# A change to a kernel

A Trainium2 kernel in raw Bass. Each change is traced through the code before it is run; then its result is given, and at the end why.

## The inputs

From the reference program:

~~~python
D_MODEL = 1024
BATCH = 1
SEQ = 256
DEPTH = 1
HEAD_DIM = 64
N_HEADS = 4
BRANCH_W = N_HEADS * HEAD_DIM
N_BRANCH = 4
Q_BLOCK = 128
CMP_BLOCK = 32
SEL_BLOCK = 64
SEL_TOPK = 16
NSA_WINDOW = 512
SWA_WINDOW = 128
SWA_KV_HEADS = 2
RET_CHUNK = 128
RMS_EPS = 1e-6
LN_EPS = 1e-5
NEG_INF = -1e30
TINY = 1e-30
FORCED_SCORE = 1e4
IN_WIDTHS = (
    BRANCH_W, 6 * HEAD_DIM, 3 * N_HEADS, BRANCH_W,
    BRANCH_W, SWA_KV_HEADS * HEAD_DIM, SWA_KV_HEADS * HEAD_DIM, BRANCH_W,
    BRANCH_W, BRANCH_W, BRANCH_W, BRANCH_W,
    BRANCH_W, BRANCH_W, BRANCH_W, BRANCH_W,
)
IN_W = sum(IN_WIDTHS)
IN_OFFSETS = tuple(int(v) for v in np.cumsum(IN_WIDTHS)[:-1])
DEPTH_2 = 2
N_A_LAYERS = DEPTH_2 // 2
N_B_LAYERS = DEPTH_2 - N_A_LAYERS
CONV_WIDTH = 31
DIFF_HEADS = 8
DIFF_HEAD_DIM = 64
DIFF_V_DIM = 2 * DIFF_HEAD_DIM
ROT_DIM = DIFF_HEAD_DIM // 4
ROPE_THETA = 500000.0
MEM_TOKENS = 256
MEM_HEADS = 4
MEM_HEAD_DIM = D_MODEL // MEM_HEADS
SUBLN_EPS = 1e-5
def setup_inputs(seed=0):
    out = dict(first_inputs(seed))
    for name, value in second_inputs(seed + 1).items():
        if name != "x":
            out[name + "_2"] = value
    return out
def setup_inputs(seed=0):
    import zlib
    import numpy as np
    out = dict(_drawn_inputs(seed))
    spreads = {}
    factors = {'b_ada': 3.063,
     'norm_g': 3.098,
     'cmp_pos': 8.0,
     'sink': 8.0,
     'norm_mix_2': 3.468,
     'norm_mem_2': 8.0,
     'norm_ffn_2': 3.117,
     'norm_final_2': 2.963,
     'conv_b_pw1_2': 5.93,
     'conv_ln_g_2': 2.907,
     'conv_ln_b_2': 5.5,
     'conv_b_pw2_2': 3.209,
     'kv_norm_2': 4.857,
     'diff_lambda_k1_2': 4.685,
     'diff_lambda_k2_2': 5.248,
     'diff_subln_g_2': 6.195}
    for name, (base, spread) in spreads.items():
        noise = np.random.default_rng([zlib.crc32(name.encode()), seed]).standard_normal(out[name].shape)
        drawn = base * np.exp(spread * noise) if base else spread * noise
        out[name] = jnp.asarray(drawn.astype(out[name].dtype))
    for name, factor in factors.items():
        out[name] = (out[name] * factor).astype(out[name].dtype)
    return out
~~~

## The kernel

This version passes the check below. Parts that the changes do not touch are left out, as marked.

~~~python
from contextlib import ExitStack
import numpy as np
import concourse.bass as bass
from concourse import mybir
F32 = mybir.dt.float32
F32R = mybir.dt.float32r
I32 = mybir.dt.int32
ALU = mybir.AluOpType
ACT = mybir.ActivationFunctionType
AX = mybir.AxisListType
P = 128
D = 1024
S = 256
NT = S // P
KT = D // P
HD = 64
NH = 4
BW = NH * HD
CMP = 32
NC = S // CMP
TAPS = 31
# ... lines 22 to 24 left out
MHT = D // MH // P
FF = 2816
FT = FF // P
CK, CN = 4, 512
# ... lines 29 to 43 left out
FIRST = {"alibi": (0, 1024), "window": (1024, 1024), "decay": (2048, 1024), "strict": (3072, 384),
         "after": (3456, 128), "cmp_bias": (3584, 64), "cmp_mask": (3648, 64), "block": (3712, 256)}
FIRST_W = 3968
def constants():
# ... lines 48 to 59 left out
    for h in range(NH):
        bias = -slopes[h] * rel
# ... lines 62 to 71 left out
    rows = np.arange(NH * NC)[:, None] // NC
# ... lines 73 to 76 left out
def chunks(w, tiles, cols):
    view = w.rearrange("(k p) n -> p k n", p=P)
    return [([(view[:, f:min(f + CK, tiles), c:c + n], n) for c, n in cols], min(CK, tiles - f), None) for f in range(0, tiles, CK)]
def first_modulation(ada, q):
    at = [(ada.shape[1] // 3 * i + q * S, S) for i in (1, 0)]
# ... lines 82 to 87 left out
def weight_plan(w):
    plan = []
    def add(m, *blocks, tiles=KT):
        for cols in blocks:
            plan.extend(chunks(m, tiles, cols))
# ... lines 93 to 96 left out
    def even(m, tiles=KT):
        add(m, *[[(c, CN)] for c in range(0, D, CN)], tiles=tiles)
    ada, w_in = w["w_ada"][0], w["w_in"][0]
    for q in range(QUARTERS):
        plan.extend(first_modulation(ada, q) + first_weights(w_in, q))
    add(w_in, [(W_C_Q, 512)], [(W_C_V, 512)])
    gate = [chunk for n in range(2) for chunk in gate_modulation(ada, n)]
    add(w_in, [(W_B_Q, 384)], [(W_B_V, 384)])
    add(w_in, [(W_A_KV + 3 * HD, HD), (W_A_KV + 5 * HD, HD + 3 * NH + BW)], [(W_A_Q, BW + 3 * HD), (W_A_KV + 4 * HD, HD)])
    for i in ORDER:
        gates, branches = ([[(m, tiles, c)] for c in range(0, D, CN)] for m, tiles in ((w["w_merge"][0, i], KT), (w["w_br"][0, i], BW // P)))
        for group in ([gates[0] + gates[1], branches[0] + branches[1]] if i == ORDER[-1] else [gates[0] + branches[0], gates[1] + branches[1]]):
            for m, tiles, c in group:
                add(m, [(c, CN)], tiles=tiles)
            if gate:
                plan.append(gate.pop(0))
# ... lines 113 to 120 stand in the diff
    def memory_use(layer):
        even(w["mem_w_q_2"][layer])
        square(w["mem_w_o_2"][layer])
    def feed(layer):
        g, u, d = w["ffn_w_gate_2"][layer], w["ffn_w_up_2"][layer], w["ffn_w_down_2"][layer]
        for f in range(2):
            plan.extend(chunks(m, KT, [(0, CN)])[f] for m in (g, u))
        for c in range(CN, FF - CN + 1, CN):
            add(g, [(c, CN)])
            add(u, [(c, CN)])
        c = FF // CN * CN
        gv, uv = (m.rearrange("(k p) n -> p k n", p=P) for m in (g, u))
# ... lines 133 to 139 stand in the diff
    square(w["w_k_shared_2"])
    square(w["w_v_shared_2"])
    even(w["diff_w_q_2"][0])
    memory(1)
# ... lines 144 to 146 left out
    return plan
# ... lines 148 to 157 left out
        self.k, self.name, self.eng = k, name, eng
        self.n, self.met, self.last, self.chunk, self.logs, self.between, self.round = 0, {}, None, 0, False, None, 0
    def tells(self, sem, *events):
        self.n += 1
        self.last = At(self.name, self.n, sem, self.k.counted(sem, 1))
        self.mark(*events)
        return self.k.sem(sem), 1
# ... lines 165 to 169 left out
    def wait_ge(self, *events):
        if self.k.dry:
            return
        for e in events:
            at = self.k.told[e] if isinstance(e, (str, tuple)) else e
            if at is not None and self.met.get(at.line, 0) < at.n:
                self.eng.wait_ge(self.k.sem(at.sem), at.value)
                self.met[at.line] = at.n
class Ring:
    def __init__(self, name, tensors):
        self.name, self.tensors, self.at, self.keys = name, tensors, {}, []
    def take(self, key):
        if key not in self.at:
            self.at[key] = len(self.keys)
            self.keys.append(key)
        return self.of(key)
    def of(self, key):
        return self.tensors[self.at.get(key, 0) % len(self.tensors)]
    def free(self, key):
        return ("free", self.name, key)
    def before(self, key):
        i = self.at.get(key, 0) - len(self.tensors)
        return self.free(self.keys[i]) if i >= 0 else None
class Operand:
    def __init__(self, name, parts, before=None):
        self.name, (self.high, self.low, *parts), self.before = name, parts, before
        self.parts = parts[0] if parts else None
    def ready(self, chunk):
        return ("ready", self.name, chunk)
    def taken(self, chunk):
        return ("taken", self.name, chunk)
    def free(self, chunk):
        return ("taken", self.before, chunk) if self.before else None
class Kernel:
    N_RAW, N_SPLIT = 4, 3
    def __init__(self, nc, ctx, w, out):
        self.nc, self.ctx, self.w, self.out = nc, ctx, w, out
        self.told, self.sems, self.dry = {}, {}, True
        self.plan = weight_plan(w)
        self.split = [i for i, (_, _, into) in enumerate(self.plan) if into is None or into[0] == "whole"]
        self.whole_weights = {into: i for i, (_, _, into) in enumerate(self.plan) if into}
# ... lines 211 to 213 left out
        self.at = self.base
# ... lines 215 to 220 left out
    def sb(self, name, shape, dt=F32, at=None):
        n = -(-4 * int(np.prod(shape[1:])) // 32) * 32
        if at is None:
            at, self.at = self.at, self.at + n
            assert self.at <= self.limit, (name, self.at)
        return self.nc.alloc_sbuf_tensor_at(name, list(shape), dt, offset=at)
    def pair(self, name, tiles, n=S, at=None):
        step = 4 * tiles * n
# ... lines 229 to 263 left out
    def layout(self):
        w = self.w
        self.limit = self.top - 4 * FIRST_W
        self.common = self.sb("common", [P, COMMON_W])
        self.ident, self.ones, self.causal, self.invfreq, self.half = (
            self.common[:, at:at + n] for at, n in (COMMON[name] for name in ("ident", "ones", "causal", "invfreq", "half")))
        self.X, self.HN = self.sb("X", [P, NT, D]), self.sb("HN", [P, NT, D])
# ... lines 271 to 276 stand in the diff
        ops = {name: Operand(name, h, before) for before, name in zip([None, *names], names)}
        self.H_first, self.H_merged, self.H_conv, self.H_ln, self.H_kv, self.H_q, self.H_att = (
            ops[name] for name in ("first", "merged", "conv", "ln", "kv", "q", "att"))
        self.H_mem, self.H_ffn = ([ops[f"{name}{layer}"] for layer in range(2)] for name in ("mem", "ffn"))
        self.w_raw = [self.sb(f"w_raw{i}", [P, CK * CN]) for i in range(self.N_RAW)]
        self.w_first = [self.sb(f"w_first{i}", [P, CK * CN], at=self.at + 4 * CK * CN * i) for i in range(self.N_SPLIT)]
        self.w_high = [self.sb(f"w_high{i}", [P, CK * CN], F32R) for i in range(self.N_SPLIT)]
        self.w_low = [self.sb(f"w_low{i}", [P, CK * CN], F32R) for i in range(self.N_SPLIT)]
        self.vector_rows, self.vector_cols = self.sb("vector_rows", [N_VECTOR_ROWS, P]), self.sb("vector_cols", [P, N_VECTOR_ROWS])
        at, self.vcol = 0, {}
        for name, (*_, n) in VECTORS.items():
# ... lines 288 to 294 left out
        self.product = Ring("product", [bank(f"product{i}") for i in range(4)])
        self.small = Ring("small", [bank(f"small{i}") for i in range(4)])
        common_end = self.at
        self.layout_condition()
        self.at = self.after_gate
# ... lines 300 to 302 left out
        self.at = common_end
# ... lines 304 to 314 left out
        self.whole = self.HN[:, 0, :].rearrange("p (k n) -> p k n", n=S)
# ... lines 316 to 348 left out
        self.taps, self.tap_rows = self.sb("taps", [P, KT, TAPS]), self.sb("tap_rows", [TAPS, D])
        self.glu, self.diagonals = self.ring("glu", 2, [P, 2, S]), self.ring("diagonal", 4, [P, 4, P])
        self.mean_of, self.diag_root = self.sb("mean_of", [P, P]), self.sb("diag_root", [P, NT, P])
        self.variance = self.sb("ln_variance", [P, S])
        self.at = after_kv
# ... lines 354 to 356 left out
        self.at = after_kv
# ... lines 358 to 361 left out
        self.at = after_junk
# ... lines 363 to 368 left out
def weave(tasks, fill=(), limit=3, ahead=False):
    tasks, active, fill = list(tasks), [], iter(fill)
    while tasks or active:
        if ahead:
            next(fill, None)
        for task in list(active):
            if next(task, "end") == "end":
                active.remove(task)
        if tasks and len(active) < limit:
            task = tasks.pop(0)
# ... lines 379 to 382 left out
    drain(fill)
def interleave(lane, queues, fill, spread=False, ahead=False):
# ... lines 385 to 397 left out
        for tasks, limit, active in queues:
# ... lines 399 to 402 left out
    while more or any(tasks or active for tasks, _, active in queues):
# ... lines 404 to 408 left out
        else:
            drain(row)
# ... lines 411 to 414 left out
        drain(row)
def drain(gen):
    for _ in gen:
        pass
def chain(*gens):
    for g in gens:
        yield from g
def raw_of(k, i):
    return chunk_view(k, k.w_raw[k.raw_at[i] % k.N_RAW], i)
def chunk_view(k, t, i):
    pieces, nk, _ = k.plan[i]
    n = sum(n for _, n in pieces)
    return t[:, 0:nk * n].rearrange("p (k n) -> p k n", k=nk)
def act_split(k, n):
    if n < len(k.split):
        i, j = k.split[n], n % k.N_SPLIT
        k.act.wait_ge(("weights", i), ("multiplied", n - k.N_SPLIT) if n >= k.N_SPLIT else None)
        k.act.eng.activation(chunk_view(k, k.w_high[j], i), raw_of(k, i), ACT.Copy).then_inc(
            *k.act.tells("weights_high", ("weights high", i)))
def vec_split(k, n, gate=True):
    if n < len(k.split):
        i, j = k.split[n], n % k.N_SPLIT
        raw, high, low = raw_of(k, i), chunk_view(k, k.w_high[j], i), chunk_view(k, k.w_low[j], i)
        k.vec.wait_ge(("weights high", i), ("weights", i), ("multiplied", n - k.N_SPLIT) if n >= k.N_SPLIT else None)
        k.vec.eng.tensor_tensor(low, raw, high.bitcast(F32), ALU.subtract).then_inc(*k.vec.tells("weights_low", ("weights low", i)))
        if gate and i + 1 < len(k.plan) and k.plan[i + 1][2] and k.plan[i + 1][2][0] == "gate":
            vec_modulation(k, *k.plan[i + 1][2])
def vec_modulation(k, name, n, first):
    V, i = k.vec, k.whole_weights[name, n, first]
    raw, total = raw_of(k, i), modulation_sums(k, name, n)
    V.wait_ge("c silu", ("weights", i), "gate bias" if name == "gate" else None)
# ... lines 446 to 454 left out
    rows = k.gate if name == "gate" else k.gains[n // 2]
    return rows[:, n % 2 * CN:(n % 2 + 1) * CN]
def act_chunk(k):
    i = k.act.chunk
    k.act.chunk += 1
    act_split(k, i + k.N_SPLIT - 1)
def vec_chunk(k):
    i = k.vec.chunk
    k.vec.chunk += 1
    vec_split(k, i + k.N_SPLIT - 1)
def pe_block(k, key, x, tiles, items, order=None, inside={}, early={}):
    pe = k.pe
    for b in range(1 + max(i[0] for i in items)):
        k.product.take((key, b))
    if order is None:
        order = [(first, items) for first in range(0, tiles, CK)]
    else:
        order = [(first, [i for i in items if i[0] in mine]) for first, mine in order]
    started = set()
    for step, (first, part) in enumerate(order):
        i = pe.chunk
        high, low = (chunk_view(k, t[i % k.N_SPLIT], k.split[i]) for t in (k.w_high, k.w_low))
        pe.wait_ge(("weights low", k.split[i]), x.ready(first // CK))
        n = 0
        for b, off, t, col, w in part:
            bank = k.product.of((key, b))
            if b not in started:
                pe.wait_ge(k.product.before((key, b)))
            for j, kt in enumerate(range(first, min(first + CK, tiles))):
                for xs, ws in ((x.low, high), (x.high, low), (x.high, high)):
                    if t is None:
                        a, r, wide = ws[:, j, col:col + P], xs[:, kt, :], S
                    else:
                        a, r, wide = xs[:, kt, t * P:(t + 1) * P], ws[:, j, col:col + w], w
                    mm = pe.eng.matmul(bank[:, off:off + wide], a, r, start=b not in started, stop=True, skip_group_check=True)
                    started.add(b)
                    n += 1
                    if (step, n) in early:
                        mm.then_inc(*pe.tells("products", early[step, n]))
                    if (step, n) in inside:
                        inside[step, n]()
                if pe.between and (t is not None or j % 2):
                    next(pe.between, None)
        pe.chunk += 1
        mm.then_inc(*pe.tells("products", ("products", key, step), ("products", key), ("multiplied", i), x.taken(first // CK)))
        yield step
# ... lines 501 to 503 left out
def pe_apart(k, key, ring, x):
# ... lines 505 to 507 left out
    for step, first in enumerate(range(0, KT, CK)):
        i = pe.chunk
        pe.chunk += 1
        high, low = (chunk_view(k, t[i % k.N_SPLIT], k.split[i]) for t in (k.w_high, k.w_low))
# ... lines 512 to 525 left out
def pe_columns(k, key, x, tiles, inside={}, early={}):
    return pe_block(k, key, x, tiles, tokens(), None, inside, early)
def pe_square(k, key, x, inside={}):
    return pe_block(k, key, x, KT, [(2 * n + t, 0, t, 0, CN) for n in range(2) for t in range(NT)],
                    [(first, (2 * n, 2 * n + 1)) for first in range(0, KT, CK) for n in range(2)], inside)
def pe_turn(k, key, src, cols, *ready):
    bank = k.small.take(key)
    k.pe.wait_ge(*ready, k.small.before(key))
    for i, c in enumerate(cols):
        tr = k.pe.eng.transpose(bank[:, i * P:(i + 1) * P], src[:, c:c + P], k.ident)
    tr.then_inc(*k.pe.tells("turned", ("turned", key)))
def turned_views(k, key, x, tile0, t, n=CK):
    at = slice(tile0, tile0 + n)
    hi, lo = (v[:, at, t * P:(t + 1) * P] for v in (x.high, x.low))
    return hi, lo, k.small.of(key)[:, 0:P * n].rearrange("p (k n) -> p k n", n=P)
def act_turn(k, key, x, tile0, t, n=CK, scale=1.0):
    hi, _, ps = turned_views(k, key, x, tile0, t, n)
    k.act.wait_ge(x.free(tile0 // CK), ("turned", key))
    k.act.eng.activation(hi, ps, ACT.Copy, scale=scale).then_inc(*k.act.tells("operand_high", ("operand high", key)))
def vec_turn(k, key, x, tile0, t, n=CK, scale=None):
    hi, lo, ps = turned_views(k, key, x, tile0, t, n)
    k.vec.wait_ge(x.free(tile0 // CK), ("turned", key), ("operand high", key))
    if scale is None:
        low = k.vec.eng.tensor_tensor(lo, ps, hi.bitcast(F32), ALU.subtract)
    else:
        low = k.vec.eng.scalar_tensor_tensor(lo, ps, scale, hi.bitcast(F32), ALU.mult, ALU.subtract)
    low.then_inc(*k.vec.tells("operand_low", x.ready(tile0 // CK), k.small.free(key)))
def pool_row(k, sem, dst, vector, *events):
    k.pool.eng.dma_start(dst, vector.rearrange("(a n) -> a n", a=1).broadcast_to((P, vector.shape[0]))).then_inc(*k.landed(sem, *events))
def pool_inverse_root(k, key, sums, width, eps, ready, scale=1.0):
# ... lines 556 to 564 left out
class Norm:
    def __init__(self, k, name, x=None, of=None):
        self.k, self.name, self.x, self.of = k, name, x, of or name
    def views(self, n, t):
        at = slice(n * CN, (n + 1) * CN)
        return self.k.X[:, t, at], self.k.HN[:, t, at], self.k.gains[0][:, at]
    def act(self, n, t):
        x, A, k = self.views(n, t)[0], self.k.act, self.k
# ... lines 573 to 589 left out
    def pe_turn(self, n, b):
        k, key = self.k, (self.name, n, b)
        bank = k.small.take(key)
        k.pe.wait_ge(("x", self.of, n, 0), ("x", self.of, n, 1), k.small.before(key))
        for j in range(2):
            c = (CK * n + 2 * b + j) * P
            for t in range(NT):
                tr = k.pe.eng.transpose(bank[:, j * S + t * P:j * S + (t + 1) * P], k.X[:, t, c:c + P], k.ident)
# ... lines 598 to 604 left out
    def act_turn(self, n):
        A = self.k.act
        for b in range(2):
            key = (self.name, n, b)
            A.wait_ge(self.x.free(n), ("turned", key))
            for hi, _, ps, gain in self.turned(n, b):
                A.eng.activation(hi, ps, ACT.Copy, scale=gain).then_inc(*A.tells("operand_high", ("operand high", key)))
# ... lines 612 to 614 left out
    def vec_turn(self, n):
        V = self.k.vec
        for b in range(2):
            key = (self.name, n, b)
            V.wait_ge(self.x.free(n), ("turned", key), ("operand high", key))
            for hi, lo, ps, gain in self.turned(n, b):
                V.eng.scalar_tensor_tensor(lo, ps, gain, hi.bitcast(F32), ALU.mult, ALU.subtract).then_inc(
                    *V.tells("operand_low", self.x.ready(n), self.k.small.free(key)))
WIDE_PLACES, NARROW_PLACES = (9, 13), (16, 24)
def pe_add_to_x(k, key, x, norm, inside={}):
    for _ in pe_square(k, key, x, {**inside, **norm.pe_behind(3, 0, WIDE_PLACES)}):
        yield
def act_add_to_x(k, norm):
    for step in range(4):
# ... lines 629 to 634 left out
    for step in range(4):
# ... lines 636 to 644 left out
def vec_add(k, bank, done, norm, n, t, scale=None, *ready):
    V, x, ps = k.vec, k.X[:, t, n * CN:(n + 1) * CN], k.product.of(bank)[:, :]
    V.wait_ge(done, *ready)
    if scale is None:
        add = V.eng.tensor_tensor(x, x, ps, ALU.add)
    else:
        add = V.eng.scalar_tensor_tensor(x, ps, scale, x, ALU.mult, ALU.add)
    add.then_inc(*V.tells("x_sums", ("x", norm.name, n, t), k.product.free(bank)))
ROWS = {"norm_g": 0, "shift": KT, "scale": 2 * KT}
# ... lines 654 to 661 left out
    at = 0
# ... lines 663 to 669 left out
    key, sums = ("columns", q), modulation_sums(k, "first", q)
    bank = k.small.take(key)
    k.pe.wait_ge(("first", q), "common", k.small.before(key))
    for j in range(4):
        mm = k.pe.eng.matmul(bank[:, j:j + 1], sums[:, j * P:(j + 1) * P], k.ones[:, 0:1], start=j == 0, stop=True, skip_group_check=True)
    mm.then_inc(*k.pe.tells("columns", key))
def pe_turn_x(k, q):
    bank = k.small.take(("x", q))
    k.pe.wait_ge("scaled x", k.small.before(("x", q)))
    for j in range(2):
        for t in range(NT):
            c = (2 * q + j) * P
            tr = k.pe.eng.transpose(bank[:, j * S + t * P:j * S + (t + 1) * P], k.scaled_x[:, t, c:c + P], k.ident)
    tr.then_inc(*k.pe.tells("turned", ("x turned", q)))
def pe_condition(k):
    pe, tr = k.pe, k.pe.eng.transpose
# ... lines 686 to 691 left out
def pe_first_block(k):
    pe, begun = k.pe, set()
# ... lines 694 to 696 left out
    for q in range(QUARTERS):
        i = pe.chunk
        weights = chunk_view(k, k.w_first[i % k.N_SPLIT], k.split[i])
# ... lines 700 to 723 left out
def act_first_quarter(k, q):
    A, columns, key = k.act, k.stat(("columns", q), 4), ("x", q)
    at, of = slice(q % 2 * 2, q % 2 * 2 + 2), slice(2 * q, 2 * q + 2)
    A.wait_ge(("x turned", q), ("columns copied", q), *([("whole read", q - 2), ("whole split", q - 2)] if q > 1 else []))
    for j in range(2):
        A.eng.activation(k.whole[:, q % 2 * 2 + j, :], k.small.of(key)[:, S * j:S * (j + 1)], ACT.Identity, scale=columns[:, j:j + 1],
                         bias=columns[:, 2 + j:3 + j]).then_inc(*A.tells("whole", ("whole", q), k.small.free(key)))
# ... lines 731 to 733 left out
    A = k.act
# ... lines 735 to 750 left out
    V, columns, ps = k.vec, k.stat(("columns", q), 4), k.small.of(("columns", q))
    gain, bias, scale = (k.cond_cols[:, ROWS[name] + 2 * q:ROWS[name] + 2 * q + 2] for name in ("norm_g", "shift", "scale"))
# ... lines 753 to 758 left out
    V, at, of = k.vec, slice(q % 2 * 2, q % 2 * 2 + 2), slice(2 * q, 2 * q + 2)
# ... lines 760 to 763 left out
    V = k.vec
# ... lines 765 to 779 left out
    at, n = FIRST[name]
# ... lines 781 to 783 left out
    at, end = FIRST[names[0]][0], sum(FIRST[names[-1]])
    k.pool.eng.dma_start(k.tables[:, at:end], k.w["first_constants"][:, at:end]).then_inc(*k.landed("load_" + names[0], *names))
def act_heads(k, key, b, dst, event, *ready):
    A, bank = k.act, k.product.of((key, b))[:, :].rearrange("p (j n) -> p j n", n=S)
# ... lines 788 to 793 left out
    for step in range(2):
# ... lines 795 to 801 left out
    A, w_v, w_z, branch = k.act, vt.shape[-1], zt.shape[-1], key[0]
    for t in range(NT):
        bank = k.product.of((key, t))
# ... lines 805 to 807 left out
    A.logs = False
# ... lines 809 to 818 left out
    for step in range(2):
# ... lines 820 to 825 left out
    V, w_z, branch = k.vec, zt.shape[-1], key[0]
    for t in range(NT):
        bank, z = k.product.of((key, t)), zt[:, t, :]
# ... lines 829 to 838 left out
    for step in range(2):
# ... lines 840 to 844 left out
    for _ in range(n):
# ... lines 846 to 848 left out
    bank = k.small.take(key)
# ... lines 850 to 854 left out
    bank, vh, mm = k.small.take(key), slice(h * HD, (h + 1) * HD), k.pe.eng.matmul
# ... lines 856 to 861 left out
    A = k.act
# ... lines 863 to 866 left out
    V = k.vec
# ... lines 868 to 870 left out
    key, y = ("y", branch), k.y_ring.of(branch)
    bank = k.small.take(key)
    k.pe.wait_ge(("y gated", branch), k.small.before(key))
    for i, (t, c) in enumerate((t, c) for t in range(NT) for c in range(0, BW, P)):
        tr = k.pe.eng.transpose(bank[:, i * P:(i + 1) * P], y[:, t, c:c + P], k.ident)
# ... lines 876 to 881 left out
    x, hi, _, ps = turned_y_views(k, branch)
# ... lines 883 to 885 left out
    x, hi, lo, ps = turned_y_views(k, branch)
# ... lines 887 to 892 left out
    A, key = k.act, ("gate", i, n)
    slot = k.sig.take(key)
    for step in range(2):
# ... lines 896 to 911 left out
    V, key, gate = k.vec, ("branch", i, n), ("gate", i, n)
    vec_chunk(k)
    slot = k.sig.of(gate)
    for t in range(NT):
        at, g, bank = k.merged[:, t, n * CN:(n + 1) * CN], slot[:, t, :], k.product.of((key, t))[:, :]
# ... lines 917 to 932 left out
    at, n = FIRST[name]
# ... lines 934 to 936 left out
    at, end = FIRST[names[0]][0], sum(FIRST[names[-1]])
# ... lines 938 to 951 left out
        src = w["cmp_pos"][0, j].rearrange("(i t) d -> t i d", i=2)
# ... lines 953 to 959 left out
    for slot, vector in enumerate((w["final_g"], w["norm_mix_2"][0])):
# ... lines 961 to 969 left out
    V, key, decay = k.vec, ("d", h), table(k, "decay", NH)
    bank, slot = k.small.of(key), k.rows.of(key)
# ... lines 972 to 977 left out
    V, y, g = k.vec, k.y_ring.of("d"), NT * NH
# ... lines 979 to 997 left out
    pe, key, n, (rows, turned) = k.pe, ("c", h), S + P, k.stick_rings
# ... lines 999 to 1001 left out
    sp, sums, after = turned.of(key), k.small.take(("c sums", h)), table(k, "after")
# ... lines 1003 to 1011 left out
    A, key, n, (rows, turned) = k.act, ("c", h), S + P, k.stick_rings
    bank, zt, sp = k.small.of(key)[:, 0:n], rows.of(key)[:, 0:n], turned.of(key)[:, 0:n]
# ... lines 1014 to 1457 left out
def pe_first_output(k):
# ... lines 1459 to 1461 left out
    conv = {(1, 36 + 3 * (NT * h + t)): lambda h=h, t=t: pe_turn_conv(k, h, t) for h in range(2) for t in range(NT)}
# ... lines 1463 to 1580 left out
def pe_memory_scores(k, layer, h):
# ... lines 1582 to 1584 left out
    for t in range(NT):
        for j in range(MHT):
            kt = h * MHT + j
# ... lines 1588 to 1590 left out
def pe_memory_turn(k, layer, h):
# ... lines 1592 to 1594 left out
    for i, (j, t) in enumerate((j, t) for j in range(2) for t in range(NT)):
        tr = pe.eng.transpose(bank[:, i * P:(i + 1) * P], s[:, t, j * P:(j + 1) * P], k.ident)
# ... lines 1597 to 1612 left out
def act_memory_exp(k, layer, h):
    A, key, scales = k.act, ("mem", layer, h), k.stat(("scales", layer), NT)
    s = k.rows.of(key)[:, :].rearrange("p (t n) -> p t n", t=NT)
    ps = k.small.of((key, "scores"))[:, :].rearrange("p (t n) -> p t n", t=NT)
# ... lines 1617 to 1656 left out
def act_attended(k, layer, h):
    hi, _, ps = attended_views(k, layer, h)
    k.act.wait_ge(("mixed", ("mem", layer, h)))
    k.act.eng.activation(hi, ps, ACT.Copy).then_inc(*k.act.tells("operand_high", ("attended high", layer, h)))
def vec_attended(k, layer, h):
    hi, lo, ps = attended_views(k, layer, h)
# ... lines 1663 to 1665 left out
def vec_memory_tops(k, layer, h):
    V, key = k.vec, ("mem", layer, h)
    k.rows.take(key)
    ps = k.small.of((key, "scores"))[:, :].rearrange("p (t n) -> p t n", t=NT)
# ... lines 1670 to 1744 left out
def act_feed(k, layer, beside=None):
    A, norm, beside = k.act, k.norms["ffn", layer], iter(beside or ())
    def gates(n, banks):
        slot = k.mids.of((layer, n))
        for b in range(len(banks)):
            at = mid_view(slot, b)
            A.wait_ge(("scaled", layer, n, b))
            A.eng.activation(at, at, ACT.Silu).then_inc(*A.tells("gated", ("gated", layer, n, b)))
    def ups(n, nb):
        slot = k.mids.of((layer, n))
        for b in range(nb):
            f = CK * n + 2 * b
            A.wait_ge(("hidden", layer, f))
            A.eng.activation(k.hidden[layer].high[:, f:f + 2, :], mid_view(slot, b), ACT.Copy).then_inc(
# ... lines 1759 to 1796 left out
    A.wait_ge(*k.all_ended(("down", layer)), ("ffn end", layer))
def vec_feed(k, layer, beside=None):
    V, norm, beside = k.vec, k.norms["ffn", layer], iter(beside or ())
    two_roots = k.ffn_roots[:, :].unsqueeze(1).broadcast_to((P, 2, S))
    def gates(n, done, banks):
        slot = k.mids.take((layer, n))
        for b, bank in enumerate(banks):
            at, ps = mid_view(slot, b), k.product.of(bank)[:, :].rearrange("p (k n) -> p k n", n=S)
            V.wait_ge(V.last, done, k.mids.before((layer, n)))
            V.eng.tensor_tensor(at, ps, two_roots, ALU.mult).then_inc(*V.tells("scaled", ("scaled", layer, n, b), k.product.free(bank)))
    def ups(n, done, banks):
        slot = k.mids.of((layer, n))
        for b, bank in enumerate(banks):
            f, hidden = CK * n + 2 * b, k.hidden[layer]
            at, ps = mid_view(slot, b), k.product.of(bank)[:, :].rearrange("p (k n) -> p k n", n=S)
            hi, lo = hidden.high[:, f:f + 2, :], hidden.low[:, f:f + 2, :]
            V.wait_ge(done, ("gated", layer, n, b))
            V.eng.tensor_tensor(at, at, ps, ALU.mult).then_inc(*V.tells("hidden", ("hidden", layer, f), k.product.free(bank)))
            V.wait_ge(("hidden", layer, f), ("hidden high", layer, f))
            V.eng.tensor_tensor(lo, at, hi.bitcast(F32), ALU.subtract).then_inc(*V.tells("operand_low", hidden.ready(f // CK), k.mids.free((layer, n))))
    def add_parts(ring, key, f, dst, *ready):
        bank = ring.of((key, f))
        V.wait_ge(("products", key, f), *ready)
# ... lines 1820 to 1832 left out
    def ups_of_last(n):
# ... lines 1834 to 1839 left out
        for b in range(2):
            at = mid_view(slot, b)
            V.wait_ge(V.last, ("gated", layer, n, b))
            V.eng.tensor_tensor(at, at, k.up_sums[b][:, :, :], ALU.mult).then_inc(*V.tells("hidden", ("hidden", layer, CK * n + 2 * b)))
        for b in range(2):
            f, at = CK * n + 2 * b, mid_view(slot, b)
            V.wait_ge(("hidden", layer, f), ("hidden high", layer, f))
            V.eng.tensor_tensor(hidden.low[:, f:f + 2, :], at, hidden.high[:, f:f + 2, :].bitcast(F32), ALU.subtract).then_inc(
                *V.tells("operand_low", hidden.ready(f // CK), k.mids.free((layer, n))))
    for step in range(4):
# ... lines 1850 to 1853 left out
        if step == 1:
            for t in range(NT):
                V.wait_ge(("root", norm.name))
                V.eng.tensor_scalar(k.ffn_diagonal[:, t, :], k.ident, norm.root(t), None, ALU.mult).then_inc(
# ... lines 1858 to 1893 left out
    V.wait_ge(*k.all_ended(("down", layer)), ("ffn end", layer))
def pool_feed(k, layer):
# ... lines 1896 to 1902 left out
    if not after.x:
        for t in range(NT):
            sums, mean = k.stat(("sums", after.name), 2 * NT), k.stat("last means", NT)[:, t:t + 1]
            k.pool.wait_ge(("last squares", 0, t), ("last squares", 1, t))
            k.pool.eng.tensor_scalar(mean, sums[:, t:t + 1], sums[:, NT + t:NT + t + 1], RMS_EPS, ALU.add, ALU.add).then_inc(*k.pool.tells("pool_steps"))
# ... lines 1908 to 1918 stand in the diff
        next(gen, None)
def pool_conv(k):
    g = k.pool
    g.eng.dma_start(k.tap_rows[:, :], k.w["conv_w_dw_2"][0]).then_inc(*k.landed("load_taps", "tap rows"))
    g.wait_ge("conv gains free")
    pool_row(k, "gain1", k.gains[1][:, :], k.w["conv_b_pw2_2"][0], "conv b2")
    root = k.stat("ln root", NT)
    g.wait_ge(g.last, "ln variances")
    g.eng.tensor_tensor(root, root, k.half[:, 0:NT], ALU.pow).then_inc(*g.tells("roots", "ln root"))
    g.ended("conv")
# ... lines 1929 to 1934 stand in the diff
    pe.mark("conv turned")
    def tap_products():
        yield
        for n, (f, group) in enumerate(TAP_GROUPS):
            if n == 0 or group[0] == 0:
                bank = k.small.take(("taps", f))
                pe.wait_ge(("glu", f), k.small.before(("taps", f)))
            slot = k.diagonals.of(n)
            pe.wait_ge(("diagonal", n))
            for i, tap in enumerate(group):
                mm = pe.eng.matmul(bank[:, 0:S], slot[:, i, :], k.conv_in[:, f, tap:tap + S], start=tap in (0, VEC_TAPS) and i == 0, stop=tap == TAPS - 1)
            mm.then_inc(*pe.tells("taps", ("taps", f), k.diagonals.free(n)))
# ... lines 1947 to 1963 stand in the diff
    next(fill, None)
    order = PE_TILES + VEC_TILES
    bank = k.small.take("ln means")
    pe.wait_ge("mean_of", k.small.before("ln means"))
    for f in order:
        pe.wait_ge(("conv out", f))
# ... lines 1970 to 1980 left out
    for t in range(NT):
        mm = pe.eng.matmul(bank[:, t:t + 1], k.variance[:, t * P:(t + 1) * P], k.ident[:, 0:1], start=t == 0, stop=True, skip_group_check=True)
# ... lines 1983 to 1985 left out
    pe.wait_ge("ln diagonal", k.small.before("ln roots"))
    pe.eng.matmul(bank[:, 0:S], k.ones, k.diag_root[:, :, :].rearrange("p t n -> p (t n)"), start=True, stop=True).then_inc(*pe.tells("spread", "ln roots"))
    drain(fill)
# ... lines 1989 to 1997 stand in the diff
        A.wait_ge("two roots")
        A.eng.activation(k.HN[:, t, 0:CN], k.HN[:, t, 0:CN], ACT.Copy, scale=k.two_roots[:, NT + t:NT + t + 1]).then_inc(
            *A.tells("conv_scaled", ("conv scaled", t, 0)))
    fill = k.fills["act"]
    next(fill)
    def diagonal(n):
        if n < len(TAP_GROUPS):
# ... lines 2005 to 2007 left out
            for i, tap in enumerate(group):
                A.eng.activation(slot[:, i, :], k.ident, ACT.Copy, scale=k.taps[:, f, tap:tap + 1]).then_inc(*A.tells("diagonals", ("diagonal", n)))
    def tap_products():
# ... lines 2011 to 2013 left out
        for n, (f, group) in enumerate(TAP_GROUPS):
            diagonal(n + 3)
            if group[-1] == TAPS - 1:
                A.wait_ge(("taps", f))
                A.eng.activation(k.conv_out[:, f, :], k.small.of(("taps", f))[:, 0:S], ACT.Identity, bias=k.vcol["b_dw"][:, f:f + 1]).then_inc(
                    *A.tells("taps_biased", ("conv out" if f in PE_TILES else "conv begun", f), k.small.free(("taps", f))))
# ... lines 2020 to 2037 stand in the diff
    drain(pe_taps)
    next(fill, None)
    sq = k.HN[:, :, :].rearrange("p t (k n) -> p (t k) n", n=S)
    A.wait_ge("conv turned")
# ... lines 2042 to 2047 left out
    for h in range(2):
        A.wait_ge(("ln scaled", h))
        for f in range(h * CK, (h + 1) * CK):
            y = k.conv_out[:, f, :]
            A.eng.activation(y, y, ACT.Silu, scale=k.vcol["ln_g"][:, f:f + 1], bias=k.vcol["ln_b"][:, f:f + 1]).then_inc(*A.tells("ln_silu", ("ln silu", h)))
    drain(fill)
    A.ended("conv")
    drain(act_add_to_x(k, k.norms["mem", 0]))
    A.wait_ge(*k.all_ended("conv"))
def vec_conv(k):
    V, pad = k.vec, TAPS - 1
    u, y = k.conv_in, k.conv_out
    for t in range(NT):
        V.wait_ge("two roots")
        V.eng.tensor_scalar(k.HN[:, t, CN:D], k.HN[:, t, CN:D], k.two_roots[:, NT + t:NT + t + 1], None, ALU.mult).then_inc(
# ... lines 2063 to 2071 stand in the diff
    V.wait_ge(V.last)
    V.eng.memset(k.mean_of[:, :], 1.0 / D).then_inc(*V.tells("mean_of", "mean_of"))
    told = {}
# ... lines 2075 to 2116 stand in the diff
    for h in range(2):
        at = slice(h * CK, (h + 1) * CK)
        V.wait_ge("ln means")
        V.eng.tensor_tensor(y[:, at, :], y[:, at, :], means, ALU.subtract).then_inc(*V.tells("ln_centred", ("ln centred", h), k.small.free("ln means")))
# ... lines 2121 to 2129 left out
    for t in range(NT):
        V.wait_ge("ln root")
        V.eng.tensor_scalar(k.diag_root[:, t, :], k.ident, root[:, t:t + 1], None, ALU.mult).then_inc(*V.tells("ln_diagonal", "ln diagonal"))
# ... lines 2133 to 2137 left out
    for h in range(2):
# ... lines 2139 to 2142 left out
        V.eng.tensor_tensor(o.low[:, at, :], y[:, at, :], o.high[:, at, :].bitcast(F32), ALU.subtract).then_inc(*V.tells("operand_low", o.ready(h)))
    drain(fill)
    V.ended("conv")
    drain(vec_add_to_x(k, "pw2", k.norms["mem", 0]))
    V.wait_ge(*k.all_ended("conv"))
# ... lines 2148 to 2212 left out
def act_turn_heads(k, name, dst, n, t):
    A, key = k.act, (name, n, t)
    A.wait_ge(("turned", key))
    A.eng.activation(dst[:, n * CK:n * CK + 4, t * P:(t + 1) * P], k.small.of(key)[:, :].rearrange("p (k n) -> p k n", n=P), ACT.Copy).then_inc(
        *A.tells("heads", (name, n), k.small.free(key)))
def act_to_heads(k, name, n, t, bank, done, *ready):
    A, dst = k.act, k.attended[:, t, n * CN:(n + 1) * CN]
    A.wait_ge(("root", "kv"), done, *ready)
    A.eng.activation(dst, k.product.of(bank)[:, 0:CN], ACT.Copy, scale=k.norms["after", 0].root(t)).then_inc(
# ... lines 2222 to 2237 left out
def pool_differential(k):
# ... lines 2239 to 2244 left out
    k.pool.wait_ge(*k.all_ended("subnorm"), "differential end")
def pe_differential(k):
# ... lines 2247 to 2260 left out
    told = {"groups": 0, "halves": 0}
    def fill():
# ... lines 2263 to 2272 left out
        drain(project)
    filling = fill()
    drain(queries(0))
    next(filling)
    pe.wait_ge(("k heads", 1), "diff values")
    def group(heads, t):
# ... lines 2279 to 2291 left out
        for c in range(0, nh * nk, P):
            tr = pe.eng.transpose(bank[:, c:c + P], rows[:, c:c + P], k.ident)
# ... lines 2294 to 2315 left out
def act_differential(k):
# ... lines 2317 to 2348 left out
    told = {"groups": 0, "halves": 0}
# ... lines 2350 to 2414 left out
def vec_differential(k):
# ... lines 2416 to 2438 left out
    told = {"groups": 0, "halves": 0}
# ... lines 2440 to 2522 left out
def vec_last_add(k, bank, done, last, n, t, norm):
    V, x, ps = k.vec, last.views(n, t)[0], k.product.of(bank)[:, :]
# ... lines 2525 to 2608 left out
~~~

## The check

Each version is built for the chip and then run in the instruction-level simulator with its race detector on. The run must end, and the outputs must be finite and agree with the reference within bounds. A version can fail by a data race, a semaphore race, a deadlock, NaN or inf, wrong values, a read of memory that it has not written, or a refusal by the build. The simulator fills memory that was never written with NaN and refuses most reads of bytes that still belong to an earlier tile.

## Change 1, to the kernel above

~~~diff
--- before.py
+++ after.py
@@ -113,8 +113,11 @@
     add(w["mem_w_k_2"][0], [(0, CN)])
     square(w["w_out"][0])
     add(w["mem_w_k_2"][0], [(CN, CN)])
-    pw1 = w["conv_w_pw1_2"][0]
-    add(pw1, *[[(c, S), (D + c, S)] for c in range(0, D, S)])
+    pw1 = w["conv_w_pw1_2"][0].rearrange("(k p) n -> p k n", p=P)
+    values = [chunk for c in range(0, D, CN) for chunk in chunks(w["mem_w_v_2"][0], KT, [(c, CN)])]
+    plan.extend(values[:2])
+    for f in range(KT):
+        plan.append(([(pw1[:, :, c + f * P:c + (f + 1) * P], P) for c in (0, D)], KT, ("gated", f)))
     def memory(layer):
         even(w["mem_w_k_2"][layer])
         even(w["mem_w_v_2"][layer])
@@ -133,7 +136,7 @@
         for f in range(0, KT, CK):
             plan.append(([(gv[:, f:f + CK, c:FF], FF - c), (uv[:, f:f + CK, c:FF], FF - c)], CK, None))
         even(d, tiles=FT)
-    even(w["mem_w_v_2"][0])
+    plan.extend(values[2:])
     square(w["conv_w_pw2_2"][0])
     memory_use(0)
     feed(0)
@@ -271,6 +274,7 @@
         self.gains_at = self.at
         self.gains = [self.sb(f"gain{i}", [P, D]) for i in range(2)]
         self.stats, self.stat_at, self.st = self.sb("stats", [P, 728]), 0, {}
+        self.whole_conv = self.sb("whole_conv", [P, KT, S], at=self.at + 4 * KT * S)
         parts = self.sb("H", [P, 2, KT, S], F32R)
         h = parts[:, 0, :, :], parts[:, 1, :, :], parts[:, :, :, :]
         names = ["first", "merged", "conv", "ln", "mem0", "ffn0", "kv", "q", "att", "mem1", "ffn1"]
@@ -1908,11 +1912,10 @@
             k.pool.wait_ge(k.pool.last)
             k.pool.eng.tensor_tensor(after.root(t), mean, k.half[:, 0:1], ALU.pow).then_inc(*k.pool.tells("roots", ("last root", t)))
     k.pool.wait_ge(*k.all_ended(("down", layer)), ("ffn end", layer))
-ON_PE = 3
+ON_PE = 2
 VEC_TILES, PE_TILES = list(range(KT - ON_PE)), list(range(KT - ON_PE, KT))
-SHARED_TILE, VEC_TAPS = VEC_TILES[-1], TAPS - 4
+SHARED_TILE, VEC_TAPS = VEC_TILES[-1], TAPS - 2
 TAP_GROUPS = [(SHARED_TILE, range(VEC_TAPS, TAPS))] + [(f, range(g, min(g + 4, TAPS))) for f in PE_TILES for g in range(0, TAPS, 4)]
-GLU = [(0, 0, None, 0, P), (0, S, None, P, P), (1, 0, None, 2 * P, P), (1, S, None, 3 * P, P)]
 ROUNDS = 1 + ON_PE * (1 + TAPS // 8)
 def steps(gen, n):
     for _ in range(n):
@@ -1929,6 +1932,19 @@
     g.wait_ge(*k.all_ended("conv"))
 def pe_turn_conv(k, h, t):
     pe_turn(k, ("conv", h, t), k.HN[:, t, :], [h * CN + P * i for i in range(CK)], ("conv scaled", t, h))
+def pe_gated(k, f):
+    pe, i, key = k.pe, k.whole_weights["gated", f], ("gated", f)
+    raw, bank = raw_of(k, i), k.product.take(key)
+    pe.wait_ge(("weights", i), k.product.before(key))
+    for kt in range(KT):
+        if kt % CK == 0:
+            pe.wait_ge(k.H_conv.ready(kt // CK))
+        for half in range(2):
+            mm = pe.eng.matmul(bank[:, half * S:(half + 1) * S], raw[:, kt, half * P:(half + 1) * P], k.whole_conv[:, kt, :], start=kt + half == 0,
+                               stop=True, skip_group_check=True)
+    mm.then_inc(*pe.tells("products", ("products", key), ("weights low", i), k.H_conv.taken(0), k.H_conv.taken(1)))
+def turned_conv(k, h, t):
+    return k.small.of(("conv", h, t))[:, 0:CK * P].rearrange("p (k n) -> p k n", n=P), k.whole_conv[:, h * CK:(h + 1) * CK, t * P:(t + 1) * P]
 def pe_conv(k):
     pe, fill = k.pe, k.fills["pe"]
     steps(fill, 2)
@@ -1947,17 +1963,15 @@
             if n % 2:
                 yield
     pe_taps = tap_products()
-    for n in range(KT // 2):
-        drain(pe_block(k, ("glu", n), k.H_conv, KT, GLU))
-        if n == 0:
-            for g in range(0, KT, 4):
-                bank = k.small.take(("tap rows", g))
-                pe.wait_ge("tap rows", k.small.before(("tap rows", g)))
-                for i in range(4):
-                    tr = pe.eng.transpose(bank[:, i * P:i * P + TAPS], k.tap_rows[:, (g + i) * P:(g + i + 1) * P], k.ident[0:TAPS, 0:TAPS])
-                tr.then_inc(*pe.tells("turned", ("tap rows turned", g)))
-        if n == KT // 2 - 2:
-            next(pe_taps)
+    for g in range(0, KT, 4):
+        bank = k.small.take(("tap rows", g))
+        pe.wait_ge("tap rows", k.small.before(("tap rows", g)))
+        for i in range(4):
+            tr = pe.eng.transpose(bank[:, i * P:i * P + TAPS], k.tap_rows[:, (g + i) * P:(g + i + 1) * P], k.ident[0:TAPS, 0:TAPS])
+        tr.then_inc(*pe.tells("turned", ("tap rows turned", g)))
+    for f in range(KT):
+        pe_gated(k, f)
+    next(pe_taps)
     for i in range(ROUNDS):
         next(pe_taps, None)
     drain(pe_taps)
@@ -1989,9 +2003,11 @@
     pe.ended("conv")
     drain(pe_add_to_x(k, "pw2", k.H_ln, k.norms["mem", 0]))
 def act_turn_conv(k):
-    for h in range(2):
-        for t in range(NT):
-            act_turn(k, ("conv", h, t), k.H_conv, h * CK, t)
+    for t in range(NT):
+        key = ("conv", 0, t)
+        ps, whole = turned_conv(k, 0, t)
+        k.act.wait_ge(k.H_conv.free(0), ("turned", key))
+        k.act.eng.activation(whole, ps, ACT.Copy).then_inc(*k.act.tells("whole_conv", k.H_conv.ready(0), k.small.free(key)))
 def act_conv(k):
     A = k.act
     for t in range(NT):
@@ -2020,18 +2036,14 @@
             if n % 2:
                 yield
     pe_taps = tap_products()
-    for n in range(KT // 2):
-        act_chunk(k)
-        act_chunk(k)
-        slot, key = k.glu.take(n), ("glu", n)
-        for i in range(2):
-            f = 2 * n + i
-            A.wait_ge(A.last, ("products", key), k.glu.before(n))
-            A.eng.activation(slot[:, i, :], k.product.of((key, 1))[:, i * S:(i + 1) * S], ACT.Sigmoid, bias=k.vcol["b_pw1"][:, KT + f:KT + f + 1]).then_inc(
-                *A.tells("glu_gates", ("glu gates", n), k.product.free((key, 1))))
-        if n == 0:
+    for f in range(KT):
+        slot, key = k.glu.take(f), ("gated", f)
+        A.wait_ge(A.last, ("products", key), k.glu.before(f))
+        A.eng.activation(slot[:, 0, :], k.product.of(key)[:, S:2 * S], ACT.Sigmoid, bias=k.vcol["b_pw1"][:, KT + f:KT + f + 1]).then_inc(
+            *A.tells("glu_gates", ("glu gates", f)))
+        if f == 0:
             A.wait_ge("taps")
-        if n == KT // 2 - 2:
+        if f == VEC_TILES[-1]:
             next(pe_taps)
     for i in range(ROUNDS):
         next(pe_taps, None)
@@ -2063,9 +2075,11 @@
             *V.tells("conv_scaled_too", ("conv scaled", t, 1)))
     fill = k.fills["vec"]
     next(fill)
-    for h in range(2):
-        for t in range(NT):
-            vec_turn(k, ("conv", h, t), k.H_conv, h * CK, t)
+    for t in range(NT):
+        key = ("conv", 1, t)
+        ps, whole = turned_conv(k, 1, t)
+        V.wait_ge(k.H_conv.free(1), ("turned", key))
+        V.eng.tensor_copy(whole, ps).then_inc(*V.tells("whole_conv", k.H_conv.ready(1), k.small.free(key)))
     next(fill)
     V.mark("conv gains free")
     V.eng.memset(u[:, :, 0:pad], 0.0).then_inc(*V.tells("vec_steps"))
@@ -2075,42 +2089,40 @@
     def residual(t):
         V.wait_ge("conv b2", "two roots")
         V.eng.scalar_tensor_tensor(k.X[:, t, :], k.X[:, t, :], k.two_roots[:, t:t + 1], k.gains[1][:, :], ALU.mult, ALU.add).then_inc(*V.tells("residuals"))
-    def tap_steps(tiles):
-        for tap in range(TAPS):
-            for i, f in enumerate(tiles):
-                src, wt = u[:, f, tap:tap + S], k.taps[:, f, tap:tap + 1]
-                if f == SHARED_TILE and tap >= VEC_TAPS:
-                    continue
-                if f == SHARED_TILE and tap == 0:
-                    told[f] = ("conv begun", f)
-                if tap == 0 and f != SHARED_TILE:
-                    V.wait_ge(("glu", f))
-                    V.eng.tensor_scalar(y[:, f, :], src, wt, k.vcol["b_dw"][:, f:f + 1], ALU.mult, ALU.add).then_inc(*V.tells("taps_vec", ("conv out", f)))
-                else:
-                    V.wait_ge(told[f])
-                    V.eng.scalar_tensor_tensor(y[:, f, :], src, wt, y[:, f, :], ALU.mult, ALU.add).then_inc(*V.tells("taps_vec", ("conv out", f)))
-                told[f] = V.last
-                yield
-    vec_taps = chain(tap_steps(VEC_TILES[:2]), tap_steps(VEC_TILES[2:]))
-    for n in range(KT // 2):
-        key = ("glu", n)
-        for step in range(2):
-            vec_chunk(k)
-            if step:
-                slot, bank = k.glu.of(n), k.product.of((key, 0))
-                for i in range(2):
-                    f = 2 * n + i
-                    V.wait_ge(("products", key), ("glu gates", n))
-                    V.eng.scalar_tensor_tensor(u[:, f, pad:pad + S], bank[:, i * S:(i + 1) * S], k.vcol["b_pw1"][:, f:f + 1], slot[:, i, :],
-                                               ALU.add, ALU.mult).then_inc(*V.tells("glu", ("glu", f), k.product.free((key, 0)), k.glu.free(n)))
-            if n:
-                steps(vec_taps, 8)
-        if n == 0:
-            for g in range(0, KT, 4):
-                V.wait_ge(V.last, ("tap rows turned", g))
-                V.eng.tensor_copy(k.taps[:, g:g + 4, :], k.small.of(("tap rows", g))[:, :].rearrange("p (k n) -> p k n", n=P)[:, :, 0:TAPS]).then_inc(
-                    *V.tells("tap_columns", "taps", k.small.free(("tap rows", g))))
-    drain(vec_taps)
+    def taps_of(f):
+        for tap in range(VEC_TAPS if f == SHARED_TILE else TAPS):
+            src, wt = u[:, f, tap:tap + S], k.taps[:, f, tap:tap + 1]
+            if f == SHARED_TILE and tap == 0:
+                told[f] = ("conv begun", f)
+            if tap == 0 and f != SHARED_TILE:
+                V.wait_ge(("glu", f))
+                V.eng.tensor_scalar(y[:, f, :], src, wt, k.vcol["b_dw"][:, f:f + 1], ALU.mult, ALU.add).then_inc(*V.tells("taps_vec", ("conv out", f)))
+            else:
+                V.wait_ge(told[f])
+                V.eng.scalar_tensor_tensor(y[:, f, :], src, wt, y[:, f, :], ALU.mult, ALU.add).then_inc(*V.tells("taps_vec", ("conv out", f)))
+            told[f] = V.last
+            yield
+    waiting, active = {f: taps_of(f) for f in VEC_TILES}, []
+    def some_taps(n, last):
+        for _ in range(n):
+            for f in VEC_TILES:
+                if len(active) < 2 and f <= last and f in waiting:
+                    active.append(waiting.pop(f))
+            if active:
+                task = active.pop(0)
+                if next(task, "end") != "end":
+                    active.append(task)
+    for g in range(0, KT, 4):
+        V.wait_ge(V.last, ("tap rows turned", g))
+        V.eng.tensor_copy(k.taps[:, g:g + 4, :], k.small.of(("tap rows", g))[:, :].rearrange("p (k n) -> p k n", n=P)[:, :, 0:TAPS]).then_inc(
+            *V.tells("tap_columns", "taps", k.small.free(("tap rows", g))))
+    for f in range(KT):
+        slot, key = k.glu.of(f), ("gated", f)
+        V.wait_ge(("products", key), ("glu gates", f))
+        V.eng.scalar_tensor_tensor(u[:, f, pad:pad + S], k.product.of(key)[:, 0:S], k.vcol["b_pw1"][:, f:f + 1], slot[:, 0, :], ALU.add, ALU.mult).then_inc(
+            *V.tells("glu", ("glu", f), k.product.free(key), k.glu.free(f)))
+        some_taps(16 if f else 12, f)
+    some_taps(KT * (TAPS + 1), KT)
     next(fill, None)
     residual(0)
     means = k.small.of("ln means")[:, 0:S].unsqueeze(1).broadcast_to((P, CK, S))
~~~

### Trace

1. The diff, in order.
 - Plan: `pw1` leaves the split stream as eight `("gated", f)` entries, with two `values` chunks ahead of them and `values[2:]` later.
 - Layout: `whole_conv` [128, 8, 256] F32, placed at `self.at + 8192`.
 - Constants: `ON_PE` 3 to 2, `VEC_TAPS` 27 to 29, `GLU` removed.
 - PE: new `pe_gated` (one product bank per f); tap-row transposes move ahead of the products. `turned_conv` is new too, for Act and Vector.
 - Act: `act_turn_conv` handles half 0 only, with one copy per t, semaphore `"whole_conv"`. The sigmoid loop runs per f.
 - Vector: half 1 copied per t, semaphore `"whole_conv"`. Taps become `taps_of` and `some_taps`, and the GLU product runs per f.

2. Plan. Does a gated chunk fit a raw slot? Two pieces of 128 over 8 k-tiles give 8*256 = 2048 elements, which equals `CK * CN` = 2048. `self.split` takes entries whose `into` is None or begins with "whole", so "gated" is excluded, and `whole_weights["gated", f]` gives the index. `vec_split` compares with "gate" exactly, so `vec_modulation` is not called for "gated". The order of `values` equals that of `even`: column 0 tiles 0-3, 4-7, then column 512. With two chunks of lookahead, the splits of values 0 and 1 fall on the two preceding `mem_w_k_2` chunks, so their raw slots can be released before the gated stream. `pe_gated` tells `("weights low", i)` when it finishes reading raw. The loader's own wait is in left-out lines.

3. `whole_conv` address. `parts` "H" starts at `self.at` and spans 2*8192 bytes per partition, so `whole_conv` is exactly its low half. Can it overwrite the merged operand still in use? Act waits `k.H_conv.free(0)`, i.e. `("taken", "merged", 0)`, before tiles 0-3, and Vector waits `free(1)` before tiles 4-7. The later writer `H_ln` waits `("taken", "conv", chunk)`, which every `pe_gated` re-marks, so f = 7 is the last. Closed.

4. `pe_gated` accumulation. Bank columns 0:256 hold values and 256:512 gates. `start` is true only at kt 0, half 0; that clears the whole bank's bits. Half 1's first matmul therefore overwrites, and later ones add, as the Trainium skill states under PSUM for two groups with disjoint columns. Stationary [128,128] and moving [128,256], both F32, output one 2 KiB bank: legal.

5. Product banks. f = 4 reuses the bank of f = 0 and waits `product.before`, i.e. `free(("gated", 0))`, told by Vector. Act reads columns 256:512, Vector columns 0:256 of the same bank; could they collide? Vector waits `("glu gates", f)`, told by Act's read, so they are serial. `glu` has two slots: Act at f = 2 waits the free told by Vector at f = 0. No cycle, since Vector at f = 0 needs only products 0 and gates 0.

6. Taps. `VEC_TILES` is 0..5, tile 5 is shared, and PE does taps 29 and 30 of it. PE groups: 1 + 2*8 = 17. `start=tap in (0, VEC_TAPS) and i == 0`: tap 29 on tiles 6 and 7 sits at i = 1 of group 28..30, so no false start. `some_taps` gives 16 + 7*12 = 100 steps during the loop. Five full tiles cost about 32 each, two active at once: tiles 0, 1, 2 finish near step 96, so tile 5, which waits `("conv begun", 5)`, starts only in the final `some_taps(256, 8)`. PE reaches its taps after f = 7, which needs `product` frees already issued. The 6*32 total is covered by 100 + 256. The deadlock question closes.

7. Tap rows. PE waits `small.before`, satisfied by the copies of the conv turns. Vector copies `taps` before its GLU loop and Act waits "taps" at f = 0 after issuing that sigmoid. No circle.

8. Semaphores of the new copies. Act: `tells("whole_conv", k.H_conv.ready(0), k.small.free(key))` for t = 0, 1. Vector: `tells("whole_conv", k.H_conv.ready(1), k.small.free(key))` for t = 0, 1. Is one semaphore raised by two engines? `tells` builds `At(self.name, self.n, sem, self.k.counted(sem, 1))` and returns `self.k.sem(sem), 1`. The engine's name enters only the `At` line; the semaphore and its count are keyed by "whole_conv" alone. So four increments from two queues go to one counter. If Act is counted first, the values are Act 1, 2 and Vector 3, 4; the reverse order swaps them.

9. Consequence. PE in `pe_gated` waits `ready(0)`, value 2 with Act counted first. Act's copies wait `taken merged 0` and the turns `("conv", 0, t)`; Vector's wait `taken merged 1` and the turns `("conv", 1, t)`. Vector formerly waited on `("operand high", key)` from Act, which ordered the two; that wait went with the removed `vec_turn`. Vector's two increments alone, or one of each, bring the counter to 2, and PE would read `whole_conv` tiles 0-3 before Act wrote them. The same holds for the `small.free` waits at value 1. In the reverse count, `ready(1)` at 2 can be met by Act.

10. Could another path order Act's pair before Vector's? Vector's `next(fill)` precedes its copies and may wait on Act's "weights high", but where `act_turn_conv` is called is left out. No printed line orders them. Nearby pairs keep distinct names per engine: "conv_scaled" against "conv_scaled_too", "taps_biased" against "taps_vec".

11. Weighing. Plan, banks, taps and aliasing close. The shared counter "whole_conv" lets different increments meet one wait. A data race on `whole_conv` would follow only as its consequence. The forecast is a semaphore race at the first conv copies.

Verdict before the run: it fails with a semaphore race (chance of passing: 14 in 100).

### Result

The version failed with a semaphore race.

~~~text
SemaphoreRace: PE (I-3375) waits for semaphore $184 whole_conv >= 1, which can be met by Activation (I-3855) (incremented it to 1) and also by DVE (I-4034) (incremented it to 3): on hardware the wait may pass after either.
~~~

## Trying a fix

Steps 8 and 9 found this fault: semaphore $184 `whole_conv` is counted 1, 2 for Activation and 3, 4 for DVE. PE's wait for 1 is for `k.small.free(("conv", 0, 0))`, and DVE's first increment can meet it. Each engine needs its own semaphore.

~~~diff
--- before.py
+++ after.py
@@ -2080,5 +2080,5 @@
         ps, whole = turned_conv(k, 1, t)
         V.wait_ge(k.H_conv.free(1), ("turned", key))
-        V.eng.tensor_copy(whole, ps).then_inc(*V.tells("whole_conv", k.H_conv.ready(1), k.small.free(key)))
+        V.eng.tensor_copy(whole, ps).then_inc(*V.tells("whole_conv_too", k.H_conv.ready(1), k.small.free(key)))
     next(fill)
     V.mark("conv gains free")
~~~

With `whole_conv_too` raised only by DVE and `whole_conv` only by Activation, each counter rises in one queue's order, and every event keeps its own producer. The patch costs one more semaphore after $184 was in use, against the 256 on the core, of which some are reserved. The main risk is a fault that this message hid, in the raw-slot loader or the fills, whose lines are left out; the printed waits on banks and aliasing appear complete. Chance of passing: 80 in 100.

The patched version passed the check.

The run confirms that separate names end the reported race and that no other fault showed in the simulator; the patched version was not run on a chip. The patch cures the fault and gives up no overlap or part of the change, at the cost of one semaphore. The message names no event, so the free of `("conv", 0, 0)` is a likely reading. Another place is Vector's wait: adding `k.H_conv.ready(0)` would order its copies after Act's, at the cost of their overlap.

## Why change 1 failed

An increment that a wait did not count is safe if it is ordered after the wait, or after the increments that the wait counted; here it is ordered after neither. In `tells`, `self.k.counted(sem, 1)` goes by name alone. Before the change, Act raised `operand_high` and Vector alone raised `operand_low` for these turns.

By the code, a chip would be exposed too: PE could overwrite a PSUM bank that Act has yet to read. Harm on a chip is not run.

The trace in hindsight. Steps 8 and 9 decided it, and step 9 named the `small.free` waits at value 1. The result settles the counting order left open in step 8: Act first. Step 6 miscounts in "16 + 7*12 = 100": `some_taps(16 if f else 12, f)` gives 12 at f = 0 and 16 after that, 124 in all. It is also off in "tiles 0, 1, 2 finish near step 96": at most two tiles alternate, and by the code these three end near steps 51, 76 and 115, with tiles 3 and 4 under way at step 124. Its conclusion, that the shared tile starts in the last call, stands. Step 2 rested on left-out loader lines, and step 10 on the unseen call of `act_turn_conv`.

To carry over. When a change splits work that one engine signalled across two engines, check whether both increment one named semaphore. If they do, and every increment is 1, each increment that a wait does not count must be ordered after that wait or after the increments that it counts; otherwise the wait may be met by the wrong engine.
